# A change to a kernel

A Trainium2 kernel in Tile. Each change is traced through the code before it is run; then its result is given, and at the end why.

## The inputs

From the reference program:

~~~python
D_MODEL = 1024
BATCH = 1
SEQ = 512
DEPTH = 2
CHUNK = 64
N_EVEN = (DEPTH + 1) // 2
N_ODD = DEPTH // 2
EPS = 1e-6
POOL_WINDOWS = (2, 4, 8, 16)
POOL_GROUP = D_MODEL // 8
POOL_WIDTH = POOL_GROUP * len(POOL_WINDOWS)
SC_WIDTH = D_MODEL // 2
SC_GROUPS = 8
CONV_WIDTH = 3
AB_IN = POOL_WIDTH + 3 * SC_WIDTH
AB_OUT = POOL_WIDTH + SC_WIDTH
GLA_HEADS = 4
GLA_DK = D_MODEL // 2
GLA_DV = D_MODEL
GLA_HK = GLA_DK // GLA_HEADS
GLA_HV = GLA_DV // GLA_HEADS
GLA_RANK = 16
GLA_TAU = 16.0
GLA_IN = 2 * GLA_DK + 2 * GLA_DV + GLA_RANK
D_FF = 2816
kernel_name = "hybrid_pool_shortconv_gla_convffn"
_drawn_inputs = setup_inputs
def setup_inputs(seed: int = 0) -> dict:
    key = jax.random.key(seed)
    ks = jax.random.split(key, 24)
    nrm = jax.random.normal
    f = jnp.float32
    return {
        "x": nrm(ks[0], (BATCH, SEQ, D_MODEL), f),
        "mix_norm": 1.0 + 0.02 * nrm(ks[1], (DEPTH, D_MODEL), f),
        "ffn_norm": 1.0 + 0.02 * nrm(ks[2], (DEPTH, D_MODEL), f),
        "ab_w_in": nrm(ks[3], (N_EVEN, D_MODEL, AB_IN), f) * D_MODEL ** -0.5,
        "pool_w": nrm(ks[4], (N_EVEN, len(POOL_WINDOWS), POOL_GROUP, POOL_GROUP), f) * POOL_GROUP ** -0.5,
        "pool_b": 0.02 * nrm(ks[5], (N_EVEN, POOL_WIDTH), f),
        "pool_scale": 1.0 + 0.02 * nrm(ks[6], (N_EVEN, POOL_WIDTH), f),
        "sc_conv_w": nrm(ks[7], (N_EVEN, CONV_WIDTH, SC_WIDTH), f) * CONV_WIDTH ** -0.5,
        "sc_conv_b": 0.02 * nrm(ks[8], (N_EVEN, SC_WIDTH), f),
        "ab_w_out": nrm(ks[9], (N_EVEN, AB_OUT, D_MODEL), f) * AB_OUT ** -0.5,
        "gla_w_in": nrm(ks[10], (N_ODD, D_MODEL, GLA_IN), f) * D_MODEL ** -0.5,
        "gla_w_g2": nrm(ks[11], (N_ODD, GLA_RANK, GLA_DK), f) * GLA_RANK ** -0.5,
        "gla_b_g": 0.1 * nrm(ks[12], (N_ODD, GLA_DK), f),
        "gla_norm": 1.0 + 0.02 * nrm(ks[13], (N_ODD, GLA_HV), f),
        "gla_w_out": nrm(ks[14], (N_ODD, GLA_DV, D_MODEL), f) * GLA_DV ** -0.5,
        "ffn_w_up": nrm(ks[15], (DEPTH, D_MODEL, 2 * D_FF), f) * D_MODEL ** -0.5,
        "ffn_conv_w": nrm(ks[16], (DEPTH, CONV_WIDTH, D_FF), f) * CONV_WIDTH ** -0.5,
        "ffn_conv_b": 0.02 * nrm(ks[17], (DEPTH, D_FF), f),
        "ffn_w_down": nrm(ks[18], (DEPTH, D_FF, D_MODEL), f) * D_FF ** -0.5,
        "final_norm": 1.0 + 0.02 * nrm(ks[19], (D_MODEL,), f),
    }
def setup_inputs(seed=0):
    import zlib
    import numpy as np
    out = dict(_drawn_inputs(seed))
    spreads = {}
    factors = {'ffn_norm': 2.883,
     'pool_b': 3.753,
     'pool_scale': 4.369,
     'sc_conv_b': 4.108,
     'gla_b_g': 3.266,
     'gla_norm': 6.956,
     'ffn_conv_b': 4.32,
     'final_norm': 2.848}
    for name, (base, spread) in spreads.items():
        noise = np.random.default_rng([zlib.crc32(name.encode()), seed]).standard_normal(out[name].shape)
        drawn = base * np.exp(spread * noise) if base else spread * noise
        out[name] = __import__('jax').numpy.asarray(drawn.astype(out[name].dtype))
    for name, factor in factors.items():
        out[name] = (out[name] * factor).astype(out[name].dtype)
    return out
~~~

## The kernel

This version passes the check below. Parts that the changes do not touch are left out, as marked.

~~~python
from contextlib import ExitStack
import concourse.bass as bass
import concourse.tile as tile
from concourse import mybir
from concourse._compat import with_exitstack
F32 = mybir.dt.float32
F32R = mybir.dt.float32r
I32 = mybir.dt.int32
RSQRT_BITS = float(0x5F3759DF)
AF = mybir.ActivationFunctionType
ALU = mybir.AluOpType
P = 128
T = 512
D = 1024
KD = D // P
# ... lines 16 to 20 left out
NTT = T // P
HEADS = 4
# ... lines 23 to 28 left out
WBLK = 1024
WPITCH = WBLK + 64
SKEW = 19
VG_SKEW = 48
NBIG = 47
NSIDE = 8
AHEAD = 1
H = T // 2
HK = KD // 2
QUARTER = HK * P
TILE_ORDER = (0, 4, 1, 5, 2, 6, 3, 7)
UNIT = 1.364
# ... lines 41 to 76 left out
def trunk_kernel(ctx, tc, xT, cols, w_first, w_lead, w_ab, w_pool, w_abo, w_vg, w_qk, w_r, w_g2, w_go, w_up, w_dn, w_ds, w_de, out):
    nc = tc.nc
    V, S, G, PE = nc.vector, nc.scalar, nc.gpsimd, nc.tensor
    cp = ctx.enter_context(tc.tile_pool(name="cp", bufs=1))
    big = ctx.enter_context(tc.tile_pool(name="big", bufs=NBIG))
    wp = ctx.enter_context(tc.tile_pool(name="wp", bufs=3))
# ... lines 83 to 86 left out
    def slot(dt=F32, name="s"):
        return big.tile([P, T], dt, tag="s", name=name)
    stage = {}
    def open_stage(name, bufs=NSIDE):
# ... lines 91 to 93 left out
        stage[name] = stage["stack"].enter_context(tc.tile_pool(name=name, bufs=bufs))
    def side(dt=F32, name="s"):
        return stage["side"].tile([P, T], dt, tag="s", name=name)
# ... lines 97 to 113 left out
        raw = wp.tile([P, WBLK], F32, tag="raw", name="raw_lead")[:, : (k1 - k0) * T]
# ... lines 115 to 119 left out
    first = wp.tile([P, WBLK], F32, tag="raw", name="raw_lead")[:, : T + KD]
# ... lines 121 to 159 left out
    def f32(ap):
        return ap.bitcast(F32)
    def split(hi, lo, src):
        S.activation(hi, src, AF.Copy)
        V.tensor_tensor(lo, src, f32(hi), ALU.subtract)
    def down_blocks():
        yield from ((j, k0, kt) for k0, kt in zip(DOWN_AT, DOWN_K) for j in range(4))
        yield from ((j, k0, kt) for j in range(4, KD) for k0, kt in zip(DOWN_AT, DOWN_K))
# ... lines 168 to 194 left out
        raw = wp.tile([P, WBLK], F32, tag="raw", name="raw")[:, :m]
# ... lines 196 to 227 left out
    def accumulate(out, wh, wl, ah, al, first=True, last=True, step=None, cut=0, loose=False, each=None):
# ... lines 229 to 233 left out
        for i, (w, a) in enumerate(((wh, ah), (wh, al), (wl, ah))):
            for k in range(n):
                PE.matmul(
                    out, w[:, k, :], a[k], start=first and i == 0 and k == 0, stop=last and i == 2 and k == n - 1,
                    skip_group_check=loose,
# ... lines 239 to 268 left out
        S.activation(y, ssum, AF.Abs_reciprocal_sqrt, bias=eps_t, scale=1.0 / width)
# ... lines 270 to 275 left out
    def norm_wide(acc, width, name="rs"):
# ... lines 277 to 283 left out
        return rs, (
            lambda: S.activation(ah, acc, AF.Copy),
            lambda: V.tensor_tensor(al, acc, f32(ah), ALU.subtract),
            totals,
            lambda: S.activation(y, b[0], AF.Abs_reciprocal_sqrt, bias=eps_t, scale=1.0 / width),
            lambda: S.activation(t, y, AF.Square),
            lambda: V.scalar_tensor_tensor(t, b[0], width * EPS, t, ALU.add, ALU.mult),
            lambda: S.activation(t, t, AF.Identity, bias=half3, scale=-0.5 / width),
            lambda: V.tensor_tensor(rs, t, y, ALU.mult),
        )
    def spread_small(y, n):
        b = bank("bc")[:, : n * P]
        for c in range(n):
            PE.matmul(
# ... lines 298 to 300 left out
    def sums(acc, c0=0, n=NTT):
        b = bank("ss")
        for c in range(n):
            PE.matmul(b[:, c : c + 1], acc[:, (c0 + c) * P : (c0 + c + 1) * P], ones[:, 0:1], start=True, stop=True)
        return b
    def norm_rows(acc, first, second):
        y4 = sp.tile([P, NTT], F32, tag="y4", name="y4")
        rs = slot(name="rs")
        after(first, lambda: rsqrt_small(y4, sums(acc)[:, :NTT], NTT, D))
        after(second, lambda: S.activation(rs, spread_small(y4, NTT), AF.Copy))
        return y4, rs
    def conv_steps(u, wname, bname, j, nj):
        acc = []
        def tap(i):
            if i == 0:
                acc.append(slot(name="cacc"))
                S.activation(acc[0], u, AF.Identity, bias=col(bname, j), scale=col(wname, 2 * nj + j))
            else:
                a = acc[0][:, i:]
                V.scalar_tensor_tensor(a, u[:, : T - i], col(wname, (2 - i) * nj + j), a, ALU.mult, ALU.add)
# ... lines 321 to 329 left out
    lo_t, hi_t = slice(0, H), slice(H, T)
    k1, k2 = range(HK), range(HK, KD)
    def mix_parts(i, gname, minus_gain):
        m = {}
        def scale():
            m["x"] = slot(name="xg")
            S.activation(m["x"], x[i], AF.Copy, scale=col(gname, i))
        def first_sum():
# ... lines 338 to 340 left out
            m["t"] = slot(name="ta"), slot(name="tb")
            V.tensor_tensor(m["t"][0][:, lo_t], xg[:, lo_t], xg[:, hi_t], ALU.subtract)
        def sums():
            xg, x2 = m["x"], x[i + HK]
            first_sum()
            ta, tb = m["t"]
            gain, minus = col(gname, i + HK), minus_gain[:, i : i + 1]
            V.scalar_tensor_tensor(tb[:, lo_t], x2[:, hi_t], gain, ta[:, lo_t], ALU.mult, ALU.add)
            V.scalar_tensor_tensor(tb[:, hi_t], x2[:, lo_t], minus, tb[:, lo_t], ALU.mult, ALU.add)
            V.scalar_tensor_tensor(ta[:, hi_t], x2[:, hi_t], gain, xg[:, hi_t], ALU.mult, ALU.subtract)
        def high():
            m["h"] = {}
            for n in (1, 0):
                m["h"][n] = slot(F32R, "th")
                S.activation(m["h"][n], m["t"][n], AF.Copy)
        def low():
            parts = {}
            for n in (1, 0):
                lo = slot(F32R, "tl")
                V.tensor_tensor(lo, m["t"][n], f32(m["h"][n]), ALU.subtract)
                parts[n] = m["h"][n], lo
            return parts
        return scale, first_sum, sums, high, low
# ... lines 364 to 374 left out
    def at(t, fn):
        events.append((t, len(events), fn))
    planned = (mybir.EngineType.PE, mybir.EngineType.DVE, mybir.EngineType.Activation)
    tail = {}
    def run_plan():
        steps = sorted(events, key=lambda e: e[:2])
        events.clear()
        with tc.manual_schedule(engines=set(planned)):
            for n, (_, _, fn) in enumerate(steps):
# ... lines 384 to 396 left out
    def seven_weights(src, base, pool, sums, behind=False, lead=None, later=0.0, begin=(26.0, 20.0, 15.4, 9.7), early=0.0):
        w = {}
        def load_sum():
            s31 = w["s31"] = stage[pool].tile([P, WBLK], F32, tag="sum", name="s31", bufs=sums)
            part = src[:, None, D : D + QUARTER].broadcast_to([P, 2, QUARTER])
            nc.sync.dma_start(s31.rearrange("p (a n) -> p a n", a=2), part)
        def add_sum():
            part = src.rearrange("p (a n) -> p a n", a=4)[:, 0:4:3, :]
            G.dma_start(w["s31"].rearrange("p (a n) -> p a n", a=2), part, accum_op=ALU.add)
        def load_left():
            w["raw", 0] = wp.tile([P, WBLK], F32, tag="raw", name="raw")
            nc.sync.dma_start(w["raw", 0], src[:, :D])
        def load_right():
            w["raw", 1] = wp.tile([P, WBLK], F32, tag="raw", name="raw")
            nc.sync.dma_start(w["raw", 1][:, QUARTER:], src[:, D + QUARTER :])
        def tiles(kind, wide):
            if wide:
                return wsp.tile([P, WPITCH], F32R, tag=kind, name=kind)[:, SKEW : SKEW + WBLK]
            tag, bufs = "s" + kind[0], 2 if pool == "up" else 1
            return stage[pool].tile([P, T + 64], F32R, tag=tag, name=tag, bufs=bufs)[:, SKEW : SKEW + T]
        def high(name, src, wide=True):
            h = tiles("hi", wide)
            S.activation(h, src(), AF.Copy)
            w[name] = (h, src)
        def low(name, wide=True):
            h, src = w[name]
            lo = tiles("lo", wide)
            V.tensor_tensor(lo, src(), f32(h), ALU.subtract)
            w[name] = (h, lo)
        def s2_sum():
            s2 = w["raw", 1][:, :QUARTER]
            V.scalar_tensor_tensor(
                s2, w["s31"][:, QUARTER:], -1.0, w["raw", 0][:, :QUARTER], ALU.mult, ALU.subtract
            )
        def s4_sum():
            s2 = w["raw", 1][:, :QUARTER]
            V.tensor_tensor(s2, w["raw", 0][:, QUARTER:], s2, ALU.subtract)
# ... lines 434 to 444 left out
        if pool == "up":
            when = (*when[:7], *((2.2, 1.5, 4.4) if lead is not None else (0.4, 1.5, 3.3)))
        if pool == "dn":
            when = (-4.2, -2.9, 0.0, -4.0, -2.2, -1.0, -0.3, 4.3, 0.9, 7.2)
        if pool == "gla":
            when = (-6.75, -4.35, -2.1, -1.6, -0.9, -0.2, 0.5, 4.4, 1.5, 5.3)
        if lead is not None and lead < 2:
# ... lines 452 to 454 left out
        for n, (t, step) in enumerate(zip(when, steps)):
            at(base + t + ((0, 0, 1.2, 1.2, 0.6, 0.6)[lead or 0] if 3 <= n <= 6 else later if n == 0 else 0.0) - (early if n < 7 else 0.0), step)
        return w
    def extra_weights(src, base, queued):
# ... lines 459 to 461 left out
            raw = e["raw"] = wp.tile([P, WBLK], F32, tag="raw", name="raw_e")
# ... lines 463 to 468 left out
        def queued_sum():
            if queued:
                G.dma_start(e["s31"], blocks[:, 0:4:3, :], accum_op=ALU.add)
        def first_sums():
            if not queued:
                r, c = e["raw"], slice(2 * EXTRA, 3 * EXTRA)
                V.tensor_tensor(r[:, 3 * EXTRA :], r[:, c], e["xe"][:, c], ALU.add)
                V.tensor_tensor(r[:, c], r[:, c], r[:, :EXTRA], ALU.add)
        def load_right():
            e["xe"] = stage["dn"].tile([P, 3 * EXTRA], F32, tag="xe", name="xe", bufs=1)
            nc.sync.dma_start(e["xe"][:, 2 * EXTRA :], src[:, 3 * EXTRA :])
        def sums():
            r, t = e["raw"], e["xe"]
            V.scalar_tensor_tensor(t[:, :EXTRA], r[:, 3 * EXTRA :], -1.0, r[:, :EXTRA], ALU.mult, ALU.subtract)
            V.tensor_tensor(t[:, EXTRA : 2 * EXTRA], r[:, EXTRA : 2 * EXTRA], t[:, :EXTRA], ALU.subtract)
# ... lines 484 to 487 left out
        def high(*args):
            h, raw = part("hi", *args)
            S.activation(h, raw, AF.Copy)
        def low(*args):
            h = part("hi", *args)[0]
            low, raw = part("lo", *args)
            V.tensor_tensor(low, raw, f32(h), ALU.subtract)
# ... lines 495 to 502 left out
    def seven_product(w, b, ops, name, out, first, ts, only=None, low_last=False, extra=None):
        if out not in b:
            b[out] = bank("st" + out)
        piece, side = LEFT[name]
        ks = [slice(side * QUARTER + k * P, side * QUARTER + (k + 1) * P) for k in range(HK)]
        h, lo = [[t[:, c] for c in ks] for t in w[piece]]
        if extra:
            i, c = EXTRA_AT[piece]
            ks = [slice((c + side) * EXTRA + k * P, (c + side) * EXTRA + (k + 1) * P) for k in range(HD - HK)]
            h, lo = [x0 + [extra[e, i][:, c] for c in ks] for x0, e in ((h, "hi"), (lo, "lo"))]
        ah, al = ops[name]()
        for i in range(3) if only is None else (only,):
            wt, a = ((h, ah), (lo, ah), (h, al))[i] if low_last else ((h, ah), (h, al), (lo, ah))[i]
            for k in range(len(a)):
                PE.matmul(
                    b[out][:, ts], wt[k], a[k],
                    start=first and i == 0 and k == 0, stop=i == 2 and k == len(a) - 1,
                    skip_group_check=True,
                )
    def negated(gname, t):
        minus = sp.tile([P, HK], F32, tag="mg", name="minus_gain", bufs=1)
        at(t, lambda: V.tensor_scalar(minus, colt[:, COLS[gname] + HK : COLS[gname] + KD], -1.0, None, ALU.mult))
        return minus
    def mix_out(name, gname, acc, lead, fetched):
# ... lines 527 to 531 left out
        def part(n, ks, first, last):
            if first:
                o[n] = (bank(name), *ready.pop(0))
            out, h, lo = o[n]
            accumulate(out, h[:, ks, :], lo[:, ks, :], y_h[ks], y_l[ks], first, last, loose=True)
        for ks, first in ((slice(0, 6), True), (slice(6, KD), False)):
            for n in range(lead):
                at(t, lambda n=n, ks=ks, first=first: part(n, ks, first, not first))
                t += 3 * (ks.stop - ks.start) * MM
                ends[n] = t
        for n in range(lead, KD):
            at(t, lambda n=n: part(n, slice(0, KD), True, True))
# ... lines 544 to 550 left out
        def outputs(n, j, e):
            def low():
                V.scalar_tensor_tensor(xl[j], x[j], col(gname, j), f32(xh[j]), ALU.mult, ALU.subtract)
            def square():
                sq[n] = acc if n == 0 else slot(name="sq")
                S.activation(sq[n], x[j], AF.Square)
                if 0 < n < KD - 1 and n != 2:
                    G.dma_start(acc if n % 2 else sq[2], sq[n], accum_op=ALU.add)
# ... lines 559 to 562 left out
            at(e + 0.9, lambda: S.activation(xh[j], x[j], AF.Copy, scale=col(gname, j)))
# ... lines 564 to 568 left out
            else:
                _, _, sums, high, split_low = parts[j - HK]
# ... lines 571 to 579 left out
        for n, j in enumerate(TILE_ORDER):
            outputs(n, j, ends[n])
        return mixed
    def ffn(l, acc, mixed, finish, ahead, halves_last=False):
# ... lines 584 to 598 left out
        def seven(j, base):
# ... lines 600 to 605 left out
            def keep(dst):
                S.activation(dst, b["x"][:, :H], AF.Copy)
# ... lines 608 to 613 left out
            def u_high():
                q["u"] = slot(name="u")
                V.scalar_tensor_tensor(q["u"][:, hi_t], b["yz"][:, hi_t], -1.0, q["k3"], ALU.mult, ALU.subtract)
            def u_scaled():
                V.tensor_tensor(q["u"], q["u"], rs, ALU.mult)
            for name, out, first, ts in (
                ("p1", "x", True, lo_t), ("p2", "yz", True, lo_t), ("p6", "x", False, lo_t), ("p5", "yz", False, hi_t),
                ("p7", "x", False, lo_t), ("p4", "x", False, lo_t), ("p3", "yz", False, hi_t),
            ):
                apart = j in (0, NF - 1)
                if apart and name == "p3":
                    out, first = "w", True
                when = PE_AT_FIRST if j == 0 else PE_AT_LAST if j == NF - 1 else PE_AT
                t = base + when[name] * UNIT + (NORM if j == 0 and when[name] > 4 else 0.0)
                for i in range(3) if j == 0 and name in ("p2", "p3") else (None,):
                    wait = 1.5 * UNIT if (name, i) == ("p2", 2) else (i or 0) * UNIT / 3
                    at(t + wait, lambda a=(name, out, first, ts, i, j == 0 and name in ("p2", "p3")): product(*a))
# ... lines 631 to 636 left out
            at(after + 4.1, lambda: S.activation(q["u"][:, lo_t], b["x"][:, :H], AF.Copy, scale=-1.0))
# ... lines 638 to 645 left out
        def split_m():
            j = len(mh)
            pool = stage["dn"] if j < NDOWN // 2 else big
            mh.append(pool.tile([P, T], F32R, tag="s", name="mh"))
            ml.append(pool.tile([P, T], F32R, tag="s", name="ml"))
            split(mh[j], ml[j], ms[j])
        mixed_m = {}
        def mix_m(i, t):
            def low_part():
# ... lines 655 to 658 left out
                split(h, lo, ms[DOWN_LEFT[i]][:, lo_t])
            def right_part():
                h, lo = slot(F32R, "bh"), slot(F32R, "bl")
                split(h, lo, ms[DOWN_RIGHT[i]])
                mixed_m["p2", i] = h[:, lo_t], lo[:, lo_t]
                mixed_m["p3", i] = h[:, hi_t], lo[:, hi_t]
            def sums():
                m1, m2 = ms[DOWN_LEFT[i]], ms[DOWN_RIGHT[i]]
                V.tensor_tensor(m1[:, lo_t], m1[:, lo_t], m1[:, hi_t], ALU.subtract)
                V.tensor_tensor(m1[:, hi_t], m2[:, hi_t], m1[:, hi_t], ALU.subtract)
                V.tensor_tensor(m2[:, hi_t], m1[:, lo_t], m2[:, hi_t], ALU.add)
                V.tensor_tensor(m2[:, lo_t], m2[:, hi_t], m2[:, lo_t], ALU.subtract)
            def ta_part():
                h, lo = (xh[i], xl[i]) if i < HK else (slot(F32R, "eh"), slot(F32R, "el"))
                split(h, lo, ms[DOWN_LEFT[i]])
                mixed_m["p5", i] = h[:, lo_t], lo[:, lo_t]
                mixed_m["p7", i] = h[:, hi_t], lo[:, hi_t]
            def tb_part():
                h, lo = (xh[HK + i], xl[HK + i]) if i < HK else (slot(F32R, "eh"), slot(F32R, "el"))
                split(h, lo, ms[DOWN_RIGHT[i]])
# ... lines 679 to 687 left out
        def gelu_table():
            ready_in = sp.tile([P, 1], F32, tag="warm", name="warm", bufs=1)
# ... lines 690 to 703 left out
        def down(j, k0, kt):
            h, lo = ready.pop(0)
            first = j not in o
            if j not in o:
                o[j] = bank("dn")
            accumulate(o[j], h, lo, mh[k0 : k0 + kt], ml[k0 : k0 + kt], first, k0 + kt == NPLAIN, loose=True)
        def down_half(half, k0, kt):
            if half == 0:
                late[k0] = ready.pop(0)
            h, lo = late[k0]
            ts = slice(half * H, half * H + H)
            if k0 == 0:
                o["half"] = bank("dn")
            accumulate(
                o["half"][:, :H], h, lo,
                [m[:, ts] for m in mh[k0 : k0 + kt]], [m[:, ts] for m in ml[k0 : k0 + kt]],
                k0 == 0, k0 + kt == NPLAIN, each=tick,
            )
        def down_seven(p, base):
# ... lines 723 to 725 left out
            def product(name):
# ... lines 727 to 730 left out
                out, first, ts = {
# ... lines 732 to 735 left out
                seven_product(w, b, ops, name, out, first, ts, extra=extra)
            def keep(tile, ts):
                if tile not in q:
                    q[tile] = slot(name=tile)
                S.activation(q[tile][:, ts], b["x"][:, lo_t], AF.Copy)
            def add_p5(tile):
                V.tensor_tensor(q[tile][:, hi_t], b["z"][:, lo_t], q[tile][:, hi_t], ALU.add)
            for n, name in enumerate(DOWN_SEVEN):
# ... lines 744 to 751 left out
        def add_x(j, out, ts=slice(0, T), queued=False):
            V.tensor_tensor(out, out, rs[:, ts], ALU.mult)
            if queued:
                G.dma_start(x[j], out, accum_op=ALU.add)
# ... lines 756 to 760 left out
        def add_right(p, queued=False):
            uu = parts[p]["uu"]
            V.tensor_tensor(uu, o[2 * p + 1], uu, ALU.subtract)
            add_x(2 * p + 1, uu, queued=queued)
        def early_right(p):
# ... lines 766 to 768 left out
            V.tensor_tensor(x[j], x[j], q["uu"], ALU.subtract)
# ... lines 770 to 772 left out
        def plain_down(j, n=None):
            nonlocal t
            while blocks and n != 0 and (blocks[0][0] == j or (j == 0 and blocks[0][0] < 4)):
                jj, k0, kt = blocks.pop(0)
                n = n and n - 1
                first = t < base + 9.5 * UNIT
                block(t - (16.0 if jj < 6 else 13.0), t - (9.3 if first else 8.0 if jj == 5 else 6.0 if jj < 5 else 5.2), t - (7.0 if first else 6.5 if jj == 5 else 4.5 if jj < 5 else 4.0))
                if halves_last and jj == KD - 1:
                    at(t, lambda a=(0, k0, kt): down_half(*a))
                    t += 1.5 * kt * MM
                else:
                    at(t, lambda a=(jj, k0, kt): down(*a))
                    t += 3 * kt * MM
# ... lines 786 to 801 left out
        for p, (j, n) in enumerate(order):
# ... lines 803 to 813 left out
        if halves_last:
            at(t, lambda: add_x(KD - 1, o["half"][:, :H], lo_t))
            at(t, lambda: finish(KD - 1, 0))
            for k0, kt in zip(DOWN_AT, DOWN_K):
                at(t, lambda a=(1, k0, kt): down_half(*a))
                t += 1.5 * kt * MM
# ... lines 820 to 829 left out
    def lead_split(n):
        raw, k0, k1 = lead[n]
        hi = wsp.tile([P, WPITCH], F32R, tag="hi", name="hi_lead")[:, : (k1 - k0) * T]
        lo = wsp.tile([P, WPITCH], F32R, tag="lo", name="lo_lead")[:, : (k1 - k0) * T]
        if n < 2:
            for c in (slice(0, 2 * P), slice(2 * P, T)):
                V.tensor_copy(hi[:, c], raw[:, c])
            for c in (slice(0, 2 * P), slice(2 * P, T)):
                V.tensor_tensor(lo[:, c], raw[:, c], f32(hi[:, c]), ALU.subtract)
        else:
            split(hi, lo, raw)
        for k in range(k0, k1):
            parts[k] = [t[:, (k - k0) * T : (k - k0 + 1) * T] for t in (hi, lo)]
    def lead_x(k):
        S.activation(xh[k], x[k], AF.Copy, scale=gains[:, k : k + 1])
        V.scalar_tensor_tensor(xl[k], x[k], gains[:, k : k + 1], f32(xh[k]), ALU.mult, ALU.subtract)
    def lead_products(k):
        for i, (w, a) in enumerate(((0, xh), (0, xl), (1, xh)) if k == 2 else ((0, xh), (1, xh), (0, xl))):
            for g in range(4):
                PE.matmul(
# ... lines 850 to 852 left out
    with tc.manual_schedule(engines=set(planned)):
        V.tensor_copy(gains, first[:, :KD])
# ... lines 855 to 882 left out
        def first_norm():
            for step in norm.pop() if norm else ():
                step()
        norm = [norm[2:]]
        accumulate(first_pc, *ready.pop(0), xh, xl, step=first_norm)
    tick()
    y_h = [slot(F32R, "yh") for _ in range(8)]
    y_l = [slot(F32R, "yl") for _ in range(8)]
    def pool_front(g, win, pu):
# ... lines 892 to 894 left out
        while sh < win:
            nxt = slot(name="pt")
            S.activation(nxt[:, :sh], cur[:, :sh], AF.Copy)
            V.tensor_tensor(nxt[:, sh:], cur[:, sh:], cur[:, : T - sh], ALU.add)
            cur, sh = nxt, sh * 2
        p = side(name="pp")
        V.scalar_tensor_tensor(p, cur, 1.0 / win, u, ALU.mult, ALU.subtract)
        V.tensor_tensor(p[:, :win], cur[:, :win], inv[:, :win], ALU.mult)
        V.tensor_tensor(p[:, :win], p[:, :win], u[:, :win], ALU.subtract)
        ph = side(F32R, "ph")
        pl = side(F32R, "pl")
        split(ph, pl, p)
        after(3 + 2 * g, lambda: pool_back(g, ph, pl))
    def pool_back(g, ph, pl):
        o = bank("po")
        PE.matmul(o, pw_h[:, g, :], ph, start=True, stop=False)
        PE.matmul(o, pw_h[:, g, :], pl, start=False, stop=False)
        PE.matmul(o, pw_l[:, g, :], ph, start=False, stop=True)
        ya = slot(name="ya")
        V.tensor_scalar(ya, o, col("pool_b", g), col("pool_scale", g), ALU.add, ALU.mult)
        split(y_h[g], y_l[g], ya)
    pw_raw = wp.tile([P, WBLK], F32, tag="raw", name="raw_pw")[:, : 4 * P]
    pw_h, pw_l = side(F32R, "pwh"), side(F32R, "pwl")
    nc.sync.dma_start(pw_raw, w_pool)
    split(pw_h, pw_l, pw_raw)
    pw_h = pw_h.rearrange("p (k n) -> p k n", k=4)
    pw_l = pw_l.rearrange("p (k n) -> p k n", k=4)
    for g, win in enumerate(WINDOWS):
        pool_front(g, win, pus[g])
    for j in range(4):
# ... lines 925 to 933 left out
        split(y_h[4 + j], y_l[4 + j], b)
# ... lines 935 to 938 left out
    def down_out(j):
        if not total:
            total.append(slot(name="acc"))
        if j >= KD - 2:
            pre_split(j, "mix1")
        square_acc(j, total[0])
    ffn(0, acc, mixed, down_out, 2)
    acc = total[0]
    starts = slot(name="starts")
    G.memset(starts, 1.0)
    for c in range(NCH):
        G.memset(starts[:, c * CHUNK : c * CHUNK + 1], 0.0)
    maskf = slot(name="maskf")
    G.memset(maskf, 1.0)
    mask3 = maskf.rearrange("p (a c) -> p a c", a=NTT)
    G.affine_select(mask3, mask3, [[0, NTT], [1, P]], ALU.is_ge, 0.0, base=0, channel_multiplier=-1)
    mask = slot(I32, "mask")
    att_t = [slot(name="att") for i in range(2)]
    for i in range(2):
# ... lines 958 to 970 stand in the diff
    g2_raw = slot(name="g2")[:STACK, :]
    nc.sync.dma_start(g2_raw, w_g2)
    g2 = slot(F32R, "g2s")[:STACK, :]
    glT = slot(F32R, "glT")[:STACK, :]
    heads = [{} for _ in range(HEADS)]
    sil = [None] * 8
    y_h, y_l = [None] * 8, [None] * 8
    def g2_split():
        S.activation(g2, g2_raw, AF.Copy)
        V.tensor_tensor(g2[64:STACK, :], g2_raw[64:STACK, :], f32(g2[64:STACK, :]), ALU.subtract)
    def low_rank():
        gb = bank("glT")
        for c in range(NTT):
            PE.transpose(gb[:STACK, c * P : (c + 1) * P], gl[c], ident)
        S.activation(glT, gb[:STACK, :], AF.Copy)
        V.tensor_tensor(glT[32:64, :], gb[32:64, :], f32(glT[32:64, :]), ALU.subtract)
    def gate_logits(h):
        zb = bank("z")
        PE.matmul(zb, g2[:, h * P : (h + 1) * P], glT, start=True, stop=True)
        heads[h]["z"] = slot(name="z")
        V.tensor_scalar(heads[h]["z"], zb, col("b_g", h), None, ALU.add)
    def gate_sizes(h):
        e = heads[h]["e"] = slot(name="e")
        S.activation(e, heads[h]["z"], AF.Abs)
    def log_gate(h):
        e = heads[h]["e"]
        S.activation(e, e, AF.Exp, scale=-1.0)
    def log_gate2(h):
        e = heads[h]["e"]
        S.activation(e, e, AF.Ln, bias=1.0)
    def log_gate3(h):
        e, z = heads[h].pop("e"), heads[h].pop("z")
        V.scalar_tensor_tensor(z, z, 0.0, e, ALU.min, ALU.subtract)
        bc = heads[h]["bc"] = slot(name="bc")
        V.tensor_tensor_scan(bc, starts, z, 0.0, ALU.mult, ALU.add)
    def decays(h):
        bc = heads[h]["bc"]
        ek = heads[h]["ek"] = slot(name="ek")
        b3 = bc.rearrange("p (a c) -> p a c", a=NCH)
        V.tensor_tensor(
# ... lines 1011 to 1013 left out
            ALU.subtract,
        )
    def decays2(h):
        enb = heads[h]["enb"] = slot(name="enb")
        S.activation(enb, heads[h]["bc"], AF.Exp, scale=-1.0 / 16.0)
    def decays3(h):
        bc, ek = heads[h].pop("bc"), heads[h]["ek"]
        S.activation(bc, bc, AF.Exp, scale=1.0 / 16.0)
        S.activation(ek, ek, AF.Exp, scale=1.0 / 16.0)
        heads[h]["eb"] = bc
    v_banks = {}
    def v_chunk(b, n, k0, kt):
        if k0 == 0:
            v_banks[b] = [bank(f"vg{c}") for c in range(NTT)]
        o = v_banks[b]
        h, lo = ready.pop(0)
        for c in range(NTT):
            cs = slice(c * P, (c + 1) * P)
            for k in range(kt):
                kk = k0 + k
                PE.matmul(o[c][:, :n], xh[kk][:, cs], h[:, k, :], start=kk == 0, stop=False)
                PE.matmul(o[c][:, :n], xl[kk][:, cs], h[:, k, :], start=False, stop=False)
# ... lines 1036 to 1042 stand in the diff
                o[:, None, 256:n].broadcast_to([P, 3, RANK]),
                y4[:, c : c + 1], None, ALU.mult,
            )
    def pairs(ap, odd):
        return ap.rearrange("p (a b c) -> p a b c", a=NTT, b=2)[:, :, odd, :]
    wide = [P, NTT, CHUNK]
    def last_decay(q, odd):
        return pairs(q["eb"], odd)[:, :, CHUNK - 1 : CHUNK]
    def keys(h):
        q = heads[h]
        k = q["k"]
        V.scalar_tensor_tensor(q["q"], q["q"], float(P) ** -0.5, q["eb"], ALU.mult, ALU.mult)
        ka = q["ka"] = slot(name="ka")
        V.tensor_tensor(pairs(ka, 0), pairs(k, 0), pairs(q["ek"], 0), ALU.mult)
        V.tensor_tensor(pairs(ka, 1), pairs(k, 1), pairs(q["enb"], 1), ALU.mult)
        kb = q["kb"] = slot(name="kb")
        V.tensor_tensor(pairs(kb, 1), pairs(k, 1), pairs(q["ek"], 1), ALU.mult)
        V.tensor_tensor(pairs(k, 0), pairs(k, 0), pairs(q["enb"], 0), ALU.mult)
    def keys2(h):
        q = heads[h]
        V.tensor_tensor(pairs(q["kb"], 0), pairs(q["ka"], 0), last_decay(q, 1).broadcast_to(wide), ALU.mult)
        q2 = q["q2"] = slot(name="q2")
        S.activation(pairs(q2, 0), pairs(q["q"], 0), AF.Copy)
        V.tensor_tensor(pairs(q2, 1), pairs(q["q"], 1), last_decay(q, 0).broadcast_to(wide), ALU.mult)
        dec = q["dec"] = sp.tile([P, NTT], F32, tag="dec", name="dec", bufs=4)
        V.tensor_tensor(dec[:, :, None], last_decay(q, 0), last_decay(q, 1), ALU.mult)
    def scores(h):
        q = heads[h]
        ab = q["ab"] = bank("att")
        for p in range(NTT):
            both = slice(p * P, (p + 1) * P)
            PE.matmul(ab[:, both], q["k"][:, both], q["q"][:, both], start=True, stop=True)
        for p in range(NTT):
            both = slice(p * P, (p + 1) * P)
            od = slice(p * P + CHUNK, (p + 1) * P)
            PE.matmul(ab[:, od], q["ka"][:, both], q["q"][:, od], start=True, stop=True)
        tb = q["tb"] = bank("kot")
        for p in range(NTT - 1):
            cs = slice(p * P, (p + 1) * P)
            PE.transpose(tb[:, cs], q["kb"][:, cs], ident)
    def masked(h):
# ... lines 1084 to 1101 stand in the diff
        st = q["st"] = [None] + [two[p // 2][:, (p % 2) * 256 : (p % 2) * 256 + 256] for p in range(NTT - 1)]
        S.activation(st[1], q["kv"][0], AF.Copy)
        for p in (1, 2):
# ... lines 1105 to 1118 stand in the diff
        def squares():
            two = [slot(name="ot") for _ in range(2)]
            q["ot"] = [two[p // 2][:, p % 2 * 256 : p % 2 * 256 + 256] for p in range(NTT)]
            small["s"] = sp.tile([P, NTT], F32, tag="os", name="os")
            for p in range(NTT):
                S.activation(
                    q["ot"][p], q["o"][p], AF.Square, scale=y4[:, p : p + 1], accum_out=small["s"][:, p : p + 1]
                )
        def mean():
            small["v"] = sp.tile([P, NTT], F32, tag="v4", name="v")
            V.tensor_scalar(small["v"], small["s"], 1.0 / 256, EPS, ALU.mult, ALU.add)
        def factor():
            r = sp.tile([P, NTT], F32, tag="t4", name="t")
            y = sp.tile([P, NTT], F32, tag="oy", name="oy")
            f = q["f"] = sp.tile([P, NTT], F32, tag="of", name="of")
            V.tensor_scalar(y.bitcast(I32), small["v"].bitcast(I32), -0.5, RSQRT_BITS, ALU.mult, ALU.add)
            for i in range(3):
                V.tensor_tensor(r, y, small["v"], ALU.mult)
                V.scalar_tensor_tensor(r, r, -0.5, y, ALU.mult, ALU.mult)
                V.scalar_tensor_tensor(y, r, 1.5, y, ALU.add, ALU.mult)
            V.tensor_tensor(f, y, y4, ALU.mult)
        def scale():
            for p in range(NTT):
                S.activation(q["ot"][p], q["o"][p], AF.Copy, scale=q["f"][:, p : p + 1])
# ... lines 1143 to 1145 left out
        at(t + root + 2.2, scale)
    def rows(h):
        q = heads[h]
        q["yt"] = [bank("yt") for _ in range(2)]
        for e in range(2):
            for p in range(NTT):
                PE.transpose(q["yt"][e][:, p * P : (p + 1) * P], q["ot"][p][:, e * P : (e + 1) * P], ident)
    def out_gate(h, e, t, split):
        i = 2 * h + e
        def gate():
            V.scalar_tensor_tensor(sil[i], heads[h]["yt"][e], col("gnorm", e), sil[i], ALU.mult, ALU.mult)
        def high():
            y_h[i] = slot(F32R, "yh")
            S.activation(y_h[i], sil[i], AF.Copy)
        def low():
            y_l[i] = slot(F32R, "yl")
            V.tensor_tensor(y_l[i], sil[i], f32(y_h[i]), ALU.subtract)
        at(t, gate)
        at(t + 0.8, high)
        at(t + split, low)
    def mix_in_plan(i, t):
        scale, _, sums, high, low = mix_parts(i, "mix1", minus_gain)
        def done():
            mixed[i] = low()
        at(t, scale)
# ... lines 1171 to 1186 left out
    first = True
    for b, (n, ks) in enumerate(zip(VG_COLS, VG_K)):
        k0 = 0
        for i, kt in enumerate(ks):
            if b or i > 1:
                next_block()
            then(kt * 12 * n * 0.000443, lambda b=b, n=n, k0=k0, kt=kt: v_chunk(b, n, k0, kt))
            k0 += kt
            if b == 0 and i == 1:
                then(0.9, lambda: rsqrt_small(y4, sums(acc)[:, :NTT], NTT, D))
                at(t + 2.0, lambda: V.scalar_tensor_tensor(y4n, y4, -1.0, y4, ALU.mult, ALU.mult))
            if b == 0 and i == 2:
                then(0.9, lambda: S.activation(rs, spread_small(y4, NTT), AF.Copy))
# ... lines 1200 to 1209 left out
        for c in range(NTT):
            at(t + 0.1 + 0.4 * c, lambda b=b, n=n, c=c: v_out(b, n, c))
    pair_ops = {}
    def settle(b, out):
        b[out] = bank("st" + out)
        PE.matmul(b[out][:, : P // 2], ones, ones[:, : P // 2], start=True, stop=True, skip_group_check=True)
    def pair(src, kind, h, between=None, early=0.0, begin=(26.0, 20.0, 15.4, 9.7), calm=None):
        nonlocal t
        w = seven_weights(src[h], t, "gla", 2, begin=[b + (early if i > 1 else 0.0) for i, b in enumerate(begin)], early=early)
# ... lines 1219 to 1221 left out
        def product(name):
            if not pair_ops:
                pair_ops.update(operands(mixed))
            out, first, ts = {
# ... lines 1226 to 1229 left out
            seven_product(w, b, pair_ops, name, out, first, ts)
        def keep(tile, ts):
            if tile not in q:
                q[tile] = slot(name=tile)
            S.activation(q[tile][:, ts], b["x"][:, lo_t], AF.Copy)
        def add_p5(tile):
            V.tensor_tensor(q[tile][:, hi_t], b["z"][:, lo_t], q[tile][:, hi_t], ALU.add)
        def left_sum():
            V.tensor_tensor(q[left], b["yz"], q[left], ALU.add)
            if kind == "qk":
                heads[h]["q"] = q["q"]
        def right_done():
            heads[h]["k"] = q["k"]
# ... lines 1243 to 1249 left out
        for n, name in enumerate(DOWN_SEVEN):
# ... lines 1251 to 1279 left out
    def head_kv(h):
        then(1.3, lambda: kv(h))
# ... lines 1282 to 1291 left out
    def head_gates(h, d, split):
        for e in range(2):
            out_gate(h, e, t + d + 0.75 * e, split)
# ... lines 1295 to 1301 left out
    gates_of(2, t - 3.0)
    head_scores(0)
    pair(w_qk, "qk", 2, {3: (lambda: head_kv(0),)}, 1.6, (17.5, 12.5, 13.5, 9.0))
    head_keys(2, 0.2)
    gates_of(3, t - 5.0)
    head_out(0, 4.5)
    head_scores(1)
    pair(w_qk, "qk", 3, {3: (lambda: head_kv(1),)}, 4.6)
    head_keys(3, 0.2)
    head_out(1)
    head_scores(2)
    pair(w_r, "r", 0, {3: (lambda: head_kv(2),)}, 4.6)
    head_out(2)
    head_scores(3)
    pair(w_r, "r", 1, {3: (lambda: head_rows(0), lambda: head_kv(3))}, 4.6)
    head_gates(0, -1.0, 1.5)
    head_rows(1)
    head_out(3, 2.6)
    pair(w_r, "r", 2, early=3.4)
    head_gates(1, 4.5, 1.5)
    pair(w_r, "r", 3, {1: (lambda: head_rows(2),), 5: (lambda: head_rows(3),)}, 1.2, (20.0, 14.5, 13.0, 9.0), 1)
    head_gates(2, -5.0, 1.5)
    head_gates(3, 3.0, 1.5)
    for i in range(2):
        block(t - 9.5 + 2.5 * i, t - 6.0 + 3.5 * i, t - 4.8 + 4.0 * i)
    run_plan()
    acc = slot(name="acc")
    open_stage("up")
    ready_in = sp.tile([P, 1], F32, tag="warm", name="warm", bufs=1)
    tc.keep_in_program_order(S.activation(ready_in, ones[:, 0:1], AF.Abs_reciprocal_sqrt))
    mixed = mix_out("go", "ffn1", acc, 2, 2)
    squares = []
    first_out = out[0]
    second_out = out[1].rearrange("(t a) b -> t (a b)", a=KD // 2)
    tokens, factors = [], []
    def last(j, half=None):
        if not squares:
            squares.append(slot(name="acc"))
        acc = squares[0]
        if half is None:
            square_acc(j, acc)
            S.activation(x[j], x[j], AF.Copy, scale=col("fin", j))
            if j == KD - 2:
                table = sp.tile([P, 1], F32, tag="warm", name="warm", bufs=1)
                S.activation(table, ones[:, 0:1], AF.Abs_reciprocal_sqrt)
            return
        ts = slice(half * 256, half * 256 + 256)
# ... lines 1349 to 1352 left out
        def part(i, t):
            if not b:
                b.append(bank("ss"))
            for c in range(2):
                PE.matmul(
                    b[0][:, c : c + 1], t[:, c * P : (c + 1) * P], ones[:, 0:1],
                    start=i == 0 and c == 0, stop=i == 1, skip_group_check=True,
                )
        def root():
            y = sp.tile([P, 2], F32, tag="v2", name="y")
            t = sp.tile([P, 2], F32, tag="t2", name="t")
            S.activation(y, b[0][:, :2], AF.Abs_reciprocal_sqrt, bias=eps_t, scale=1.0 / D)
# ... lines 1365 to 1367 left out
        if half == 0:
            S.activation(x[j][:, ts], x[j][:, ts], AF.Copy, scale=col("fin", j))
# ... lines 1370 to 1384 left out
        def turn(k):
            for c in range(2):
                at = ts.start + c * P
                src = xf[:, c * P : (c + 1) * P] if k == j else x[k][:, at : at + P]
                PE.transpose(to[c][k // 4][:, k % 4 * P : k % 4 * P + P], src, ident)
# ... lines 1390 to 1394 left out
        for c in range(2):
            for k in range(KD - 2, KD):
                PE.transpose(first_rows[:, (2 * c + k - KD + 2) * P :][:, :P], x[k][:, c * P : (c + 1) * P], ident)
# ... lines 1398 to 1400 left out
        first = slot(name="first")
        for c in range(2):
            cs = slice(2 * c * P, 2 * c * P + 2 * P)
            S.activation(first[:, cs], first_rows[:, cs], AF.Copy, scale=factors[0][:, c : c + 1])
        nc.sync.dma_start(first_out[D - 2 * P :, :].rearrange("(c p) n -> p c n", c=2), first.rearrange("p (c n) -> p c n", c=2))
        for c in range(2):
            res = [slot(name="res") for e in range(2)]
            S.activation(res[0], to[c][0], AF.Copy, scale=y2[:, c : c + 1])
            V.tensor_scalar(res[1], to[c][1], y2[:, c : c + 1], None, ALU.mult)
            for e in range(2):
                queue = nc.scalar if c and not e else nc.sync
                queue.dma_start(second_out[c * P : (c + 1) * P, e * T : (e + 1) * T], res[e])
    def scale_first(ks):
        ts, b = slice(0, 256), tokens[0]
# ... lines 1415 to 1419 left out
_OUTS = [((2, D, T // 2), "float32")]
# ... lines 1421 to 1424 left out
def kernel(**inputs):
# ... lines 1426 to 1429 left out
    def chunks(v):
        return v.reshape(-1, P).T
# ... lines 1432 to 1441 left out
    for n, ks in zip(VG_COLS, VG_K):
        k0 = 0
        for kt in ks:
            parts.append(vg[k0 : k0 + kt, :, c0 : c0 + n].transpose(1, 0, 2).reshape(P, kt * n))
            k0 += kt
        c0 += n
    g2 = np.zeros((STACK, T), a["gla_w_g2"].dtype)
# ... lines 1449 to 1454 left out
    host = {
        "xT": a["x"][0].T,
# ... lines 1457 to 1484 left out
    for i, (shape, dtype) in enumerate(_OUTS):
# ... lines 1486 to 1491 left out
    first = np.concatenate([o[0][: D - 2 * P].T, o[0][D - 2 * P :]], axis=1)
    return np.concatenate([first, o[1].reshape(T // 2, D)])[None]
~~~

## The check

Each version is built for the chip and then run in the instruction-level simulator with its race detector on. The run must end, and the outputs must be finite and agree with the reference within bounds. A version can fail by a data race, a semaphore race, a deadlock, NaN or inf, wrong values, a read of memory that it has not written, or a refusal by the build. The simulator fills memory that was never written with NaN and refuses most reads of bytes that still belong to an earlier tile. Tile gives a tile its slot at its first write; tiles of one tag take their slots in the order in which the code first writes them, while other ready work may be reordered; a deadlock over slots is found when the kernel is built.

## Change 1, to the kernel above

~~~diff
--- before.py
+++ after.py
@@ -958,13 +958,18 @@
         G.memset(att_t[i], 0.0)
     open_stage("gla")
     def v_tile(c):
-        return slot(name="vt") if c == NTT - 1 else stage["gla"].tile([P, T], F32, tag="v", name="vt", bufs=NSIDE - 2)
+        return slot(F32R, "vt") if c == NTT - 1 else stage["gla"].tile([P, T], F32R, tag="v", name="vt", bufs=NSIDE - 2)
     vtok = [[v_tile(c) for _ in range(2)] for c in range(NTT)]
+    vlow = [[None] * 2 for c in range(NTT)]
     gl = [sp.tile([P, STACK], F32, tag="gl", name="gl", bufs=4) for _ in range(NTT)]
     for c in range(NTT):
         G.memset(gl[c], 0.0)
     def vcols(c, a, n):
         return vtok[c][a // T][:, a % T : a % T + n]
+    def vlows(c, a, n):
+        if vlow[c][a // T] is None:
+            vlow[c][a // T] = slot(F32R, "vl")
+        return vlow[c][a // T][:, a % T : a % T + n]
     y4 = sp.tile([P, NTT], F32, tag="y4", name="y4")
     y4n = sp.tile([P, NTT], F32, tag="y4", name="y4n")
     rs = slot(name="rs")
@@ -1036,7 +1041,9 @@
                 PE.matmul(o[c][:, :n], xh[kk][:, cs], lo[:, k, :], start=False, stop=kk == KD - 1)
     def v_out(b, n, c):
         o = v_banks[b][c]
-        S.activation(vcols(c, b * 256, 256), o[:, :256], AF.Copy, scale=y4n[:, c : c + 1])
+        v = vcols(c, b * 256, 256)
+        S.activation(v, o[:, :256], AF.Copy, scale=y4n[:, c : c + 1])
+        V.scalar_tensor_tensor(vlows(c, b * 256, 256), o[:, :256], y4n[:, c : c + 1], f32(v), ALU.mult, ALU.subtract)
         if n > 256:
             V.tensor_scalar(
                 gl[c].rearrange("p (a r) -> p a r", a=3)[:, :, :RANK],
@@ -1084,18 +1091,23 @@
         ab, att = heads[h].pop("ab"), att_t[h % 2]
         V.copy_predicated(pairs(att, 0)[:CHUNK], pairs(mask, 0)[:CHUNK], pairs(ab, 0)[:CHUNK])
         V.copy_predicated(pairs(att, 1), pairs(mask, 1), pairs(ab, 1))
+        heads[h]["att"] = slot(F32R, "ath"), slot(F32R, "atl")
+        split(*heads[h]["att"], att)
     def key_rows(h):
         q = heads[h]
-        q["kt"] = slot(name="kt")
-        S.activation(q["kt"][:, : T - P], q.pop("tb")[:, : T - P], AF.Copy)
+        q["kt"] = slot(F32R, "kt"), slot(F32R, "ktl")
+        split(*[t[:, : T - P] for t in q["kt"]], q.pop("tb")[:, : T - P])
+    def three(out, w, cs, c, h, first):
+        wh, wl = w
+        v, vl = vcols(c, h * 256, 256), vlows(c, h * 256, 256)
+        for i, (a, b) in enumerate(((wh, v), (wh, vl), (wl, v))):
+            PE.matmul(out, a[:, cs], b, start=first and i == 0, stop=i == 2, skip_group_check=True)
     def kv(h):
         q = heads[h]
         kvb = [bank("kv") for _ in range(2)]
         q["kv"] = [kvb[p // 2][:, (p % 2) * 256 : (p % 2) * 256 + 256] for p in range(NTT - 1)]
         for p in range(NTT - 1):
-            PE.matmul(
-                q["kv"][p], q["kt"][:, p * P : (p + 1) * P], vcols(p, h * 256, 256), start=True, stop=True
-            )
+            three(q["kv"][p], q["kt"], slice(p * P, (p + 1) * P), p, h, p % 2 == 0)
     def states(h):
         q = heads[h]
         two = [slot(name="st") for _ in range(2)]
@@ -1105,14 +1117,12 @@
             V.scalar_tensor_tensor(st[p + 1], st[p], q["dec"][:, p : p + 1], q["kv"][p], ALU.mult, ALU.add)
     def outputs(h):
         q = heads[h]
-        att = att_t[h % 2]
         two = [bank("o") for _ in range(2)]
         q["o"] = [two[p // 2][:, p % 2 * 256 : p % 2 * 256 + 256] for p in range(NTT)]
         for p in range(NTT):
-            cs = slice(p * P, (p + 1) * P)
-            PE.matmul(q["o"][p], att[:, cs], vcols(p, h * 256, 256), start=True, stop=p == 0)
-            if p:
-                PE.matmul(q["o"][p], q["q2"][:, cs], q["st"][p], start=False, stop=True)
+            three(q["o"][p], q["att"], slice(p * P, (p + 1) * P), p, h, p % 2 == 0)
+        for p in range(1, NTT):
+            PE.matmul(q["o"][p], q["q2"][:, p * P : (p + 1) * P], q["st"][p], start=False, stop=True, skip_group_check=True)
     def out_norm(h, t, root=2.2):
         q = heads[h]
         small = {}
~~~

### Trace

1. Hunks in order.
 - a: `v_tile` becomes F32R, in tag "v" of stage "gla" (6 bufs) and, for c == 3, two `slot`s of `big`. `vlow` plus `vlows` add up to 4 x 2 F32R slots of tag "s" in `big`.
 - b: `v_out` adds one DVE `scalar_tensor_tensor` per (b, c) that reads PSUM bank vg{c} and writes `vlows`.
 - c: `masked` adds two slots, "ath" and "atl", and a split of `att`. `key_rows` holds two slots instead of one, 384 columns written. `three` is new. `kv` issues three products per p in the "kv" banks.
 - d: `outputs` issues `three` for p = 0..3, then the state products for p = 1..3, with start only at even p.

2. Are the dtypes and operands legal? `slot(dt=F32, name="s")` takes `slot(F32R, "vl")` in the right positions. `v` is written by an ACT Copy into F32R and its remainder by DVE into F32R, as `lead_x` does with `xh` and `xl`. The new DVE op has one PSUM tensor `o[:, :256]`, one SBUF tensor `f32(v)` and a [P, 1] scalar, so it has a single PSUM input. In `key_rows` the split reads `tb` from PSUM and `hi` from SBUF, again one PSUM input. In `three` both operands are F32R on every trip; `q2` and `st` are both F32. Legal.

3. Is the remainder correct? `v = round(o * y4n)` and `vl = o * y4n - v`, with the same column of `y4n`. Then wh·v + wh·vl + wl·v leaves out only the low-low term. The two engines read bank vg{c} one after the other, because DVE reads `v`, which ACT writes from that bank. No value error and no simultaneous read arises here.

4. Do the PSUM flags hold when two groups share a bank? `kv`: p = 0 uses columns 0..255 of kvb[0], start at i = 0, and ends. p = 1 uses columns 256..511 with start False throughout. The Trainium skill's PSUM page says a first_mm clears bits over the whole 2 KiB bank for the written quadrants, and a later matmul without it overwrites where the bit is clear. At p = 1 the first product finds clear bits and overwrites; the next two add. p = 2 starts kvb[1]. Right.

5. `outputs`: p = 0 starts two[0], p = 1 overwrites cleared columns, p = 2 starts two[1], p = 3 overwrites. The state products p = 1, 2, 3 come after, with start False, and the bits are set, so they add. No start occurs in a bank after another group's partial sum there needs to be kept. `skip_group_check=True` is on all of them. Right.

6. Are all bytes written before being read? `kt` pieces are written in columns 0..383, and `kv` reads p = 0..2, at most column 383. `ath`/`atl` are split from the whole of `att`, zeroed by `G.memset(att_t[i], 0.0)` and then predicated. `vlow[c][a // T]` for a = h*256 gives h = 0, 1 in tile 0 and h = 2, 3 in tile 1; `v_out` covers each half for b = 0..3 at `b * 256`. The tuple under `heads[h]["att"]` is set in `masked` and read in `outputs`. `split` is the outer function in both `masked` and `key_rows`; the parameter of that name belongs to `out_gate` and `head_gates`. This closes.

7. Do the new slots fit in `big`? The pool has NBIG = 47 slots of one tag, and every `slot()` draws on it. The plan fixes the order on PE, DVE and ACT, so a first write that finds no free slot can be rescued only by instructions that can run before it. Where x, xh and xl live is in left-out lines; they are counted as outside `big`. Long-lived slots during the "qk" pairs:
 - `mixed`: four entries, each two highs and two lows by `slot(F32R, "th")` and `slot(F32R, "tl")`: 16.
 - `rs`, `mask`: 2. `att_t`: 2. `vt` for c = 3: 2 (tile 0 until outputs(1), tile 1 until outputs(3)).
 - `starts`, `g2` and `glT`: at most 3 until the gates of head 3 are done.
 That is 22, or 25 with the last three. The text before this change has nothing else of long life. `vlow` adds 8: 30, or 33. Four of those go only after outputs(1), the other four only after outputs(3).

8. Correction by recount: 16 + 2 + 2 + 2 = 22 and with three more 25; with `vlow` 30 and 33. These replace any looser sum.

9. The per-head slots around `pair(w_qk, "qk", 2, ...)`, `head_keys(2, 0.2)`, `gates_of(3, t - 5.0)`, `head_out(0, 4.5)`, `head_scores(1)`:
 - Head 0 has had `head_scores(0)` and `head_kv(0)`, and `outputs(0)` is still to come. It holds q2 (1), `st` (2), and now `ath`, `atl` (2): 5. Before the change: 3.
 - Head 1 has had its keys, and `head_scores(1)` comes after `head_out(0, ...)`. It holds q, k, ka, kb, q2: 5.
 - Head 2 at `keys(2)`: q and k from the pair, eb, ek, enb from its gates, then ka and kb before ek and enb come free: 7.
 - Head 3's gates begin about 5 before the end of the pair: bc, ek, enb once done: 3, or e and z at first.
 Sum before the change: 22 + 3 + 5 + 7 + 3 = 40, which leaves room under 47 for pair temporaries. After: 30 + 5 + 5 + 7 + 3 = 50 against 47.

10. Does an earlier moment relieve this? While `starts`, `g2` and `glT` still live and head 3 has one or two slots, head 2 has five: 33 + 5 + 5 + 5 + 1 = 49. That is also above 47. Slots of head 0 come free only by `outputs(0)`, and the four `vlow` tiles of heads 0 and 1 only by `outputs(1)`, which stands behind `head_scores(1)` and another pair. `keys(2)` on DVE precedes the PE work that would release the four `vlow` tiles. A first write of "kb" or "ek" would wait on a reader that stands behind it in the plan. The exact offsets inside `head_out`, `head_keys` and `gates_of` are in left-out lines, so a shift of a few slots stays open.

11. Could the demand fall enough? With head 0's outputs placed before `keys(2)`, the sum would be 45 without pair temporaries. The next pair (qk 3) repeats the pressure: 30 + head 1's 5 + head 2's 5 + head 3's q, k, eb, ek, enb, ka, kb 7 = 47, before any temporary, if head 0's two `ot` tiles are left out. They live until `head_rows(0)` in pair "r" 1, so 49.

12. SBUF space: the pools keep their buffer counts and dtypes keep 4 bytes, so no byte is added. The failure, if any, is one of slots and not of space.

13. Weighing: values, flags, writes and operand rules hold. The only fault found is the slot demand in `big`: ten to eleven extra live tiles against 47, near 49 or 50 at two separate places, with engine order fixed by the plan. The forecast is that the build finds a slot wait that no earlier instruction can end. What could still save it is the hidden placement of the head steps.

Verdict before the run: it deadlocks (chance of passing: 27 in 100).

### Result

The version deadlocked.

~~~text
DeadlockException: Deadlock detected!
Tile s31_6670 (needed by I-6671, InstDMACopy from kernel.py::402) is waiting for a slot of tag 'sum' of pool 'gla' (bufs=2); all of that tag's slots are held by s31_6228, s31_6447.
Tile raw_6600 (needed by I-6601, InstDMACopy from kernel.py::411) is waiting for a slot of tag 'raw' (without tag= or offset=, a tile's tag is its name) of pool 'wp' (bufs=3); all of that tag's slots are held by raw_6301, raw_6397, raw_6532.
Tile k_6480 (needed by I-6481, InstActivation from kernel.py::1244) is waiting for a slot of tag 's' of pool 'big' (bufs=47); all of that tag's slots are held by ath_6368, atl_6369, att_5374, att_5375, bc_5974, bc_6094, ek_6320, ek_6466, enb_6305, enb_6464, k_6297, ka_6340, kb_6343, mask_5373, q2_6233, q2_6373, q_6224, q_6393, rs_5400, st_6442, st_6443, th_5544, th_5546, th_5640, th_5642, th_5727, th_5729, th_5832, th_5834, tl_5548, tl_5550, tl_5648, tl_5650, tl_5741, tl_5743, tl_5842, tl_5844, vl_5629, vl_5633, vl_5637, vl_5645, vl_5967, vl_5970, vl_5977, vl_5982, vt_5388, vt_5389.
If the tiles on a line above must be live at the same time, raise bufs= for their tag or give some of them another tag.
  line 1498, in kernel: with tile.TileContext(nc) as tc:
~~~

## Trying a fix

Steps 7 and 9 found this fault. The message's 47 holders of tag 's' include eight `vl`, `ath_6368`, `atl_6369` and two `att`; `k_6480`, likely head 2's, finds none free, and `ka` and `kb` would make 50. Fewer low parts must live at once.

~~~diff
--- before.py
+++ after.py
@@ -954,12 +954,11 @@
     G.affine_select(mask3, mask3, [[0, NTT], [1, P]], ALU.is_ge, 0.0, base=0, channel_multiplier=-1)
     mask = slot(I32, "mask")
-    att_t = [slot(name="att") for i in range(2)]
+    att_t = [slot(name="att")] * 2
     for i in range(2):
         G.memset(att_t[i], 0.0)
     open_stage("gla")
     def v_tile(c):
-        return slot(F32R, "vt") if c == NTT - 1 else stage["gla"].tile([P, T], F32R, tag="v", name="vt", bufs=NSIDE - 2)
+        return slot(name="vt") if c == NTT - 1 else stage["gla"].tile([P, T], F32, tag="v", name="vt", bufs=NSIDE - 2)
     vtok = [[v_tile(c) for _ in range(2)] for c in range(NTT)]
-    vlow = [[None] * 2 for c in range(NTT)]
     gl = [sp.tile([P, STACK], F32, tag="gl", name="gl", bufs=4) for _ in range(NTT)]
     for c in range(NTT):
@@ -967,8 +966,4 @@
     def vcols(c, a, n):
         return vtok[c][a // T][:, a % T : a % T + n]
-    def vlows(c, a, n):
-        if vlow[c][a // T] is None:
-            vlow[c][a // T] = slot(F32R, "vl")
-        return vlow[c][a // T][:, a % T : a % T + n]
     y4 = sp.tile([P, NTT], F32, tag="y4", name="y4")
     y4n = sp.tile([P, NTT], F32, tag="y4", name="y4n")
@@ -1042,7 +1037,5 @@
     def v_out(b, n, c):
         o = v_banks[b][c]
-        v = vcols(c, b * 256, 256)
-        S.activation(v, o[:, :256], AF.Copy, scale=y4n[:, c : c + 1])
-        V.scalar_tensor_tensor(vlows(c, b * 256, 256), o[:, :256], y4n[:, c : c + 1], f32(v), ALU.mult, ALU.subtract)
+        S.activation(vcols(c, b * 256, 256), o[:, :256], AF.Copy, scale=y4n[:, c : c + 1])
         if n > 256:
             V.tensor_scalar(
@@ -1100,9 +1093,13 @@
     def three(out, w, cs, c, h, first):
         wh, wl = w
-        v, vl = vcols(c, h * 256, 256), vlows(c, h * 256, 256)
+        v, vl = heads[h]["v"][c]
         for i, (a, b) in enumerate(((wh, v), (wh, vl), (wl, v))):
             PE.matmul(out, a[:, cs], b, start=first and i == 0, stop=i == 2, skip_group_check=True)
     def kv(h):
         q = heads[h]
+        two = [(slot(F32R, "vh"), slot(F32R, "vl")) for _ in range(2)]
+        q["v"] = [[t[:, p % 2 * 256 : p % 2 * 256 + 256] for t in two[p // 2]] for p in range(NTT)]
+        for p in range(NTT):
+            split(*q["v"][p], vcols(p, h * 256, 256))
         kvb = [bank("kv") for _ in range(2)]
         q["kv"] = [kvb[p // 2][:, (p % 2) * 256 : (p % 2) * 256 + 256] for p in range(NTT - 1)]
~~~

Values stay F32, and `kv` splits one head's into four slots that end with `outputs`. With one shared `att`, the message's 47 become 42, and `k`, `ka`, `kb` make 45; the qk 3 pair peaks near 44. All three products remain, and every part read is written. The risk is a higher peak in left-out timing, or the added ACT and DVE splits in the plan closing another wait, though their sources are written long before. Chance of passing: 83 in 100.

The patched version passed the check.

The run confirms that the patched version builds and passes; the counts of 42, 45 and 44 were not printed by it and rest partly on left-out placements, and the version was not run on a chip. The patch cures the fault and keeps all three products. It gives up the overlap of two `att` tiles and the split in `v_out`. No run tested the patch without the shared `att`, so its need is not proven.

## Why change 1 failed

The deciding rule is that a first write needs a free slot of its tag, and under `with tc.manual_schedule(engines=set(planned)):` the reader that would free one cannot be moved ahead of that write if the fixed order of its engine puts it behind work that waits for the write. The message gives the first half; the second rests on the plan's order, partly left out. Before the change the same lines were protected by room: the values had no low parts, and a head held no split of `att`, so step 9's count stayed below `bufs`. The waits for `s31_6670` and `raw_6600` are likely consequences.

On a chip. The build stops while the instructions are being ordered, so no program exists and nothing reaches a chip.

The trace in hindsight. The forecast was right. Steps 7 and 9 decided it: 22 long-lived slots, eight `vl`, and head 0 at 5 with head 1 at 5 all match the message.

Step 10 is false: "`starts`, `g2` and `glT` still live" gives 49, yet none of them is held, and `bc_6094` (likely head 3's) carries a lower id than `q_6224`. Its 'A first write of "kb" or "ek" would wait' is false too: the waiting tile is `k_6480`, with head 2 at 4 slots and the total 47. Step 9's 50 at `keys(2)` was therefore never reached. Its sentence that head 3's gates begin about 5 before the end of the pair, with `e` and `z` at first, is likely false too: by its id `bc_6094` was made before `q_6224`, so only `ek` and `enb` were new there; the count of 3 stands.

Step 11's second peak of 49 was not reached by the failing build. The pass of the patched version shows only that its own, smaller demand closes there. The order of `keys(2)` and `outputs(0)` rested on left-out offsets; the result does not settle it, since the build stopped at `k_6480`, ahead of both.

To carry over. When a change to a Tile kernel adds live tiles to a shared tag, count every live slot at each first write between the new tiles' creation and their last read, pair outputs such as `k` included, against `bufs`. A first write that finds no slot free is still safe if the last use that frees one can run before it; it deadlocks if that use is ordered after it.
